# A change to a kernel

A Trainium2 kernel in Tile. Each change is traced through the code before it is run; then its result is given, and at the end why.

## The inputs

From the reference program:

~~~python
D_MODEL = 1024
BATCH = 1
SEQ = 1024
DEPTH = 1
CHUNK = 64
W_LRU = D_MODEL
LRU_HEADS = 16
LRU_HEAD_DIM = W_LRU // LRU_HEADS
CONV_WIDTH = 4
LRU_C = 8.0
W_POOL = D_MODEL
POOL_WINDOWS = (2, 4, 8, 16)
POOL_GROUPS = len(POOL_WINDOWS)
POOL_GROUP_DIM = W_POOL // POOL_GROUPS
LN_EPS = 1e-5
DEEPNORM_ALPHA = (2.0 * DEPTH) ** 0.25
DEEPNORM_BETA = (8.0 * DEPTH) ** -0.25
IN_WIDTH = 2 * W_LRU + 2 * W_POOL + 2 * D_MODEL
kernel_name = "hybrid_rglru_multiscale_pool_gated"
_drawn_inputs = setup_inputs
def setup_inputs(seed: int = 0) -> dict:
    key = jax.random.key(seed)
    ks = jax.random.split(key, 20)
    f32 = jnp.float32
    x = jax.random.normal(ks[0], (BATCH, SEQ, D_MODEL), f32)
    w_in = jax.random.normal(ks[1], (DEPTH, D_MODEL, IN_WIDTH), f32) * D_MODEL ** -0.5
    b_in = 0.01 * jax.random.normal(ks[2], (DEPTH, IN_WIDTH), f32)
    conv_w = jax.random.normal(ks[3], (DEPTH, CONV_WIDTH, W_LRU), f32) * CONV_WIDTH ** -0.5
    conv_b = 0.01 * jax.random.normal(ks[4], (DEPTH, W_LRU), f32)
    w_rgate = jax.random.normal(ks[5], (DEPTH, LRU_HEADS, LRU_HEAD_DIM, LRU_HEAD_DIM), f32) * LRU_HEAD_DIM ** -0.5
    b_rgate = 0.01 * jax.random.normal(ks[6], (DEPTH, W_LRU), f32)
    w_igate = jax.random.normal(ks[7], (DEPTH, LRU_HEADS, LRU_HEAD_DIM, LRU_HEAD_DIM), f32) * LRU_HEAD_DIM ** -0.5
    b_igate = 0.01 * jax.random.normal(ks[8], (DEPTH, W_LRU), f32)
    a_c = jax.random.uniform(ks[9], (DEPTH, W_LRU), f32, 0.9, 0.999)
    sig = a_c ** (1.0 / LRU_C)
    lru_lambda = jnp.log(sig) - jnp.log1p(-sig)
    w_pool = jax.random.normal(ks[10], (DEPTH, POOL_GROUPS, POOL_GROUP_DIM, POOL_GROUP_DIM), f32) * POOL_GROUP_DIM ** -0.5
    b_pool = 0.01 * jax.random.normal(ks[11], (DEPTH, W_POOL), f32)
    pool_scale = 1.0 + 0.1 * jax.random.normal(ks[12], (DEPTH, W_POOL), f32)
    w_proj_a = jax.random.normal(ks[13], (DEPTH, W_LRU, D_MODEL), f32) * (W_LRU ** -0.5 * DEEPNORM_BETA)
    w_proj_b = jax.random.normal(ks[14], (DEPTH, W_POOL, D_MODEL), f32) * (W_POOL ** -0.5 * DEEPNORM_BETA)
    w_out = jax.random.normal(ks[15], (DEPTH, D_MODEL, D_MODEL), f32) * (D_MODEL ** -0.5 * DEEPNORM_BETA)
    b_out = 0.01 * jax.random.normal(ks[16], (DEPTH, D_MODEL), f32)
    ln_gain = 1.0 + 0.02 * jax.random.normal(ks[17], (DEPTH, D_MODEL), f32)
    ln_bias = 0.02 * jax.random.normal(ks[18], (DEPTH, D_MODEL), f32)
    return {"x": x, "w_in": w_in, "b_in": b_in, "conv_w": conv_w, "conv_b": conv_b,
            "w_rgate": w_rgate, "b_rgate": b_rgate, "w_igate": w_igate, "b_igate": b_igate,
            "lru_lambda": lru_lambda, "w_pool": w_pool, "b_pool": b_pool, "pool_scale": pool_scale,
            "w_proj_a": w_proj_a, "w_proj_b": w_proj_b, "w_out": w_out, "b_out": b_out,
            "ln_gain": ln_gain, "ln_bias": ln_bias}
def setup_inputs(seed=0):
    import zlib
    import numpy as np
    out = dict(_drawn_inputs(seed))
    spreads = {}
    factors = {'b_in': 8.0,
     'conv_b': 8.0,
     'w_rgate': 2.686,
     'b_rgate': 200.0,
     'b_igate': 200.0,
     'b_pool': 8.0,
     'pool_scale': 6.966,
     'b_out': 6.838,
     'ln_gain': 23.812,
     'ln_bias': 24.028}
    for name, (base, spread) in spreads.items():
        noise = np.random.default_rng([zlib.crc32(name.encode()), seed]).standard_normal(out[name].shape)
        drawn = base * np.exp(spread * noise) if base else spread * noise
        out[name] = __import__('jax').numpy.asarray(drawn.astype(out[name].dtype))
    for name, factor in factors.items():
        out[name] = (out[name] * factor).astype(out[name].dtype)
    return out
~~~

## The kernel

This version passes the check below.

~~~python
from contextlib import ExitStack
import concourse.bass as bass
import concourse.tile as tile
from concourse import mybir
from concourse._compat import with_exitstack
F32 = mybir.dt.float32
F32R = mybir.dt.float32r
AF = mybir.ActivationFunctionType
ALU = mybir.AluOpType
P = 128
S = 1024
D = 1024
NK = D // P
H = 512
ALPHA = 2.0 ** 0.25
LRU_C = 8.0
EPS = 1e-5
WINDOWS = (2, 4, 8, 16)
PAD = 16
WARM = 8
NW = 14
NWORK = 10
FIRST = 100000
AHEAD = 500
C_BIN = 0
C_CONVB = 48
C_CONVW = 56
C_BR = 88
C_BI = 96
C_LAM = 104
C_BP = 112
C_PS = 120
NPC = 128
@with_exitstack
def layer_kernel(ctx: ExitStack, tc: tile.TileContext, xq, x, w_in, par, wg, w_pool, wpa, wpb, w_out, rows, out):
    nc = tc.nc
    def pool(name, bufs, space=None):
        kw = {} if space is None else {"space": space}
        return ctx.enter_context(tc.tile_pool(name=name, bufs=bufs, **kw))
    const = pool("const", 1)
    xpool = pool("xpool", 28)
    wpool = pool("wpool", NW)
    kpool = pool("kpool", NWORK)
    epool = pool("epool", 4)
    gpool = pool("gpool", 2)
    psum = pool("psum", 8, bass.MemoryType.PSUM)
    dram = pool("dram", 8, bass.MemoryType.DRAM)
    def xt(name, dt=F32R, shape=(P, 2, H)):
        return xpool.tile(list(shape), dt, tag="x", name=name)
    def wt(name, dt=F32R, shape=(P, 2, H)):
        return wpool.tile(list(shape), dt, tag="w", name=name)
    def kt(name, dt=F32, w=S):
        return kpool.tile([P, w], dt, tag="k", name=name)
    def et(name):
        return epool.tile([P, H], F32, tag="e", name=name)
    def bank(name):
        return psum.tile([P, H], F32, tag="ps", name=name)
    ctx.enter_context(tc.manual_schedule(engines={mybir.EngineType.PE, mybir.EngineType.Pool}))
    HALF = [slice(0, H), slice(H, S)]
    V, A = nc.vector, nc.scalar
    par_sb = const.tile([P, NPC], F32, name="par_sb")
    def pcol(base, c):
        return par_sb[:, base + c:base + c + 1]
    def split(raw, hi, lo):
        A.copy(hi, raw)
        V.tensor_tensor(lo, raw, hi.bitcast(F32), ALU.subtract)
    def passes(ps, w, m, first, last):
        (wh, wl), (mh, ml) = w, m
        for i, (a, b) in enumerate(((wh, mh), (wh, ml), (wl, mh))):
            nc.tensor.matmul(ps, a, b, start=first and i == 0, stop=last and i == 2, skip_group_check=True)
    KQ = 4
    class Weights:
        def __init__(self, name, w1, w2):
            self.name, self.out, self.tiles = name, {}, {}
            self.ra, self.rb = wt(f"ra_{name}", F32), wt(f"rb_{name}", F32)
            nc.sync.dma_start(self.ra, w1)
            nc.sync.dma_start(self.rb, w2)
        def pair(self, tag, js):
            hi, lo = self.tiles[tag] = wt(f"{tag}h_{self.name}"), wt(f"{tag}l_{self.name}")
            for i, j in enumerate(js):
                self.out[j] = (hi[:, i, :], lo[:, i, :])
            return hi, lo
        def split(self, tag, raw, js):
            split(raw, *self.pair(tag, js))
        def sums67(self):
            ra, rb = self.ra, self.rb
            self.p23, self.p14 = wt(f"p23_{self.name}", F32), wt(f"p14_{self.name}", F32)
            V.tensor_tensor(self.p14[:, 0, :], rb[:, 0, :], rb[:, 1, :], ALU.add)
            V.tensor_tensor(self.p23[:, 0, :], self.p14[:, 0, :], ra[:, 0, :], ALU.add)
            V.tensor_tensor(self.p23[:, 1, :], ra[:, 0, :], rb[:, 0, :], ALU.add)
        def sum53(self):
            V.tensor_tensor(self.p14[:, 1, :], self.p23[:, 0, :], self.ra[:, 1, :], ALU.add)
        def split4(self):
            hl = wt(f"wd_{self.name}")
            split(self.rb[:, 1, :], hl[:, 0, :], hl[:, 1, :])
            self.out[4] = (hl[:, 0, :], hl[:, 1, :])
        def step(self, js):
            if js == "12":
                self.split("wa", self.ra, (1, 2))
            elif js == "67":
                self.sums67()
                self.split("wb", self.p23, (6, 7))
            elif js == "53":
                self.sum53()
                self.split("wc", self.p14, (5, 3))
            else:
                self.split4()
    def product(ps, w, X, j, first, last):
        for q in range(KQ):
            sl = slice(q * P, (q + 1) * P)
            passes(ps, (w[j][0][:, sl], w[j][1][:, sl]), X[j][q], first and q == 0, last and q == KQ - 1)
    class Group:
        def __init__(self, name, w, X, *takes):
            self.name, self.w, self.X, self.takes = name, w, X, takes
        def mul(self, ps, j, first, last):
            product(ps, self.w, self.X, j, first, last)
        def copied(self, n, ps):
            t = et(f"{n}_{self.name}")
            with tc.high_priority(offset=FIRST):
                A.copy(t, ps)
            return t
        def take(self, i, *args):
            with tc.high_priority(offset=FIRST):
                self.takes[i](*args)
        def m1(self):
            self.a = bank(f"a_{self.name}")
            self.mul(self.a, 1, True, False)
            self.t1 = self.copied("m1", self.a)
        def m2(self):
            e = bank(f"e_{self.name}")
            self.mul(e, 2, True, True)
            self.take(0, e, self.t1)
        def m6(self):
            self.mul(self.a, 6, False, False)
            self.u2 = self.copied("u2", self.a)
        def m7(self):
            self.c = bank(f"c_{self.name}")
            self.mul(self.c, 7, True, False)
            self.t7 = self.copied("m7", self.c)
        def m5(self):
            self.mul(self.a, 5, False, False)
            self.take(3, self.a, self.t7)
        def m4(self):
            self.mul(self.c, 4, False, True)
            self.take(2, self.c, self.u2)
        def m3(self):
            self.mul(self.a, 3, False, True)
            self.take(1, self.a)
        def sums(self, between):
            self.m7()
            between()
            self.a = bank(f"a_{self.name}")
            self.mul(self.a, 6, True, False)
            self.u2 = self.copied("u2", self.a)
            self.m4()
            self.m5()
        def rest1(self):
            b = bank(f"b_{self.name}")
            self.mul(b, 1, True, True)
            self.t1 = self.copied("m1", b)
            with tc.high_priority(offset=FIRST):
                self.takes[4](self.t1)
        def rest3(self):
            self.mul(self.a, 3, False, True)
            self.take(1, self.a, self.t1)
    XA, ZA, XB, ZB, GA, GB = (8 * i for i in range(6))
    order = [("G", 0)]
    for c in range(6):
        order += [("A", c), ("G", c + 1)]
    order += [("A", 6), ("G", 7), ("A", 7)] + [("B", c) for c in range(NK)]
    def blocks_of(kind, c):
        if kind == "A":
            return XA + c, ZA + c
        if kind == "B":
            return XB + c, ZB + c
        sec = GA if c < 4 else GB
        return sec + c % 4, sec + c % 4 + 4
    def weights_steps(i):
        kind, c = order[i]
        n1, n2 = blocks_of(kind, c)
        return Weights(f"{kind}{c}", w_in[n1], w_in[n2])
    def load_group(i):
        with tc.high_priority(offset=AHEAD):
            w = weights_steps(i)
            for js in ("67", "53", "4", "12") if i >= len(order) - 2 else ("12", "67", "4", "53"):
                w.step(js)
        return w.out
    gw = {}
    def load_g(c):
        raw = gpool.tile([P, P], F32, tag="gr", name=f"gr{c}")
        hi = gpool.tile([P, P], F32R, tag="gh", name=f"gh{c}")
        lo = gpool.tile([P, P], F32R, tag="gl", name=f"gl{c}")
        nc.sync.dma_start(raw, wg[c])
        split(raw, hi, lo)
        gw[c] = hi, lo
    HEAD = [slice(0, 64), slice(64, 128)]
    LO, HI = HEAD
    sc_a = const.tile([P, 8], F32, name="sc_a")
    sc_t = const.tile([P, 8], F32, name="sc_t")
    nps = const.tile([P, 8], F32, name="nps")
    def both(t, m1):
        for sl in HALF:
            V.tensor_tensor(t[:, sl], t[:, sl], m1, ALU.add)
    y_d = {n: dram.tile([NK, P, S], F32, tag=f"y{n}", name=f"y{n}") for n in "ab"}
    def negative(c):
        return HALF[1 if c < KQ else 0]
    def store_y(n, c, y):
        nc.sync.dma_start(y_d[n][c], y)
    def summed(name, *terms):
        t = dram.tile([KQ, P, H], F32, tag=name, name=name)
        nc.gpsimd.dma_start(t, terms[0])
        for u in terms[1:]:
            add_to(t, u)
        return t
    def add_to(t, u):
        nc.gpsimd.dma_start(t, u, accum_op=ALU.add, max_dma_last_dim=2048)
    def weight_sums(n, w):
        a11, a12, a21, a22 = (w[KQ * i:KQ * i + KQ, :, KQ * k:KQ * k + KQ, :].rearrange("n p k m -> n p (k m)")
                              for i in range(2) for k in range(2))
        p1 = summed(f"p1{n}", a21, a22)
        p2 = summed(f"p2{n}", a11, p1)
        src["w", n] = {1: a11, 2: a12, 4: a22, 5: p1, 6: p2, 7: summed(f"p3{n}", a11, a21),
                       3: summed(f"p4{n}", a12, p2)}
    def input_sums1(n):
        b11, b12 = (y_d[n][0:KQ, :, sl] for sl in HALF)
        t1 = summed(f"t1{n}", b11, b12)
        src["x", n] = {1: b11, 5: t1, 7: summed(f"t3{n}", b12), 6: summed(f"t2{n}", t1), 4: summed(f"t4{n}", t1)}
    def input_sums2(n):
        b21, b22 = (y_d[n][KQ:, :, sl] for sl in HALF)
        for j in (6, 7, 4):
            add_to(src["x", n][j], b22)
        add_to(src["x", n][4], b21)
        src["x", n].update({2: b21, 3: b22})
    src = {}
    def a_outputs(c):
        xp, zt = kt(f"xp{c}", w=S + 3), kt(f"z{c}")
        V.memset(xp[:, 0:3], 0.0)
        def c11(ps, m1):
            V.scalar_tensor_tensor(xp[:, 3:3 + H], ps, pcol(C_BIN + XA, c), m1, ALU.add, ALU.add)
        def c12(ps, rest=None):
            if rest is None:
                A.activation(xp[:, 3 + H:], ps, AF.Identity, bias=pcol(C_BIN + XA, c))
            else:
                V.scalar_tensor_tensor(xp[:, 3 + H:], ps, pcol(C_BIN + XA, c), rest, ALU.add, ALU.add)
        def c21(ps, u2):
            V.tensor_tensor(zt[:, HALF[0]], ps, u2, ALU.add)
        def c22(ps, m7):
            V.tensor_tensor(zt[:, HALF[1]], ps, m7, ALU.add)
        def c2(m1):
            both(zt, m1)
        return (xp, zt), (c11, c12, c21, c22, c2)
    def a_front(c, xp, zt):
        xc = kt(f"xc{c}")
        V.tensor_scalar(xc, xp[:, 0:S], pcol(C_CONVW, 4 * c), pcol(C_CONVB, c), ALU.mult, ALU.add)
        for j in range(1, 4):
            V.scalar_tensor_tensor(xc, xp[:, j:j + S], pcol(C_CONVW, 4 * c + j), xc, ALU.mult, ALU.add)
        xh, xl = kt(f"xch{c}", F32R), kt(f"xcl{c}", F32R)
        split(xc, xh, xl)
        A.activation(zt, zt, AF.Silu, bias=pcol(C_BIN + ZA, c), scale=-1.0)
        return xc, xh, xl
    def a_gates(c, xc, xh, xl, sz):
        gh, gl = gw[c]
        if c + 1 < NK:
            load_g(c + 1)
        r, i = kt(f"r{c}"), kt(f"i{c}")
        for h in range(2):
            pg = [bank(f"ps_g{c}_{h}_{n}") for n in range(2)]
            for k, (w, m) in enumerate(((gh, xh), (gh, xl), (gl, xh))):
                for n in range(2):
                    nc.tensor.matmul(pg[n], w[HEAD[n], :], m[HEAD[n], HALF[h]], start=k == 0, stop=k == 2)
            for t, half, ps, s, cb in ((r, LO, pg[0], LO, C_BR), (r, HI, pg[1], HI, C_BR),
                                       (i, LO, pg[0], HI, C_BI), (i, HI, pg[1], LO, C_BI)):
                A.activation(t[half, HALF[h]], ps[s], AF.Sigmoid, bias=par_sb[s, cb + c:cb + c + 1])
        a = kt(f"a{c}")
        A.activation(a, r, AF.Exp, scale=sc_a[:, c:c + 1])
        t = r
        A.activation(t, r, AF.Tanh, scale=sc_t[:, c:c + 1])
        V.tensor_tensor(i, i, xc, ALU.mult)
        V.scalar_tensor_tensor(i, a, 1.0, i, ALU.add, ALU.mult)
        V.scalar_tensor_tensor(a, a, 1.0, t, ALU.add, ALU.mult)
        V.tensor_scalar(a, a, -1.0, 1.0, ALU.mult, ALU.add)
        A.activation(t, t, AF.Sqrt)
        V.tensor_tensor(i, i, t, ALU.mult)
        hs = t
        V.tensor_tensor_scan(hs, a, i, 0.0, ALU.mult, ALU.add)
        V.tensor_tensor(hs, hs, sz, ALU.mult)
        A.mul(hs[:, negative(c)], hs[:, negative(c)], -1.0)
        store_y("a", c, hs)
        if c == KQ - 1:
            input_sums1("a")
            weight_sums("a", wpa)
            weight_sums("b", wpb)
        elif c == NK - 1:
            input_sums2("a")
    sg_d = {sec: dram.tile([NK, P, S], F32, tag=f"sg{sec}", name=f"sg{sec}") for sec in (GA, GB)}
    def g_outputs(sec, d):
        t = [kt(f"sg{sec}_{d + 4 * i}") for i in range(2)]
        def done(i, h, src, scale):
            A.activation(t[i][:, HALF[h]], src, AF.Sigmoid, bias=pcol(C_BIN + sec, d + 4 * i), scale=scale)
        def c11(ps, m1):
            V.tensor_tensor(t[0][:, HALF[0]], ps, m1, ALU.add)
        def c12(ps, rest=None):
            if rest is not None:
                V.tensor_tensor(rest, ps, rest, ALU.add)
                ps = rest
            done(0, 1, ps, 1.0)
        def c21(ps, u2):
            V.tensor_tensor(t[1][:, HALF[0]], ps, u2, ALU.add)
        def c22(ps, m7):
            V.tensor_tensor(t[1][:, HALF[1]], ps, m7, ALU.add)
        def store(i):
            nc.sync.dma_start(sg_d[sec][d + 4 * i], t[i])
        def finish():
            done(0, 0, t[0][:, HALF[0]], 1.0)
            store(0)
            A.activation(t[1], t[1], AF.Sigmoid, bias=pcol(C_BIN + sec, d + 4), scale=-1.0)
            store(1)
        def plain(i, ps):
            for h in range(2):
                done(i, h, ps[h], 1.0)
            store(i)
        def c2(m1):
            both(t[1], m1)
        finish.plain = plain
        return finish, (c11, c12, c21, c22, c2)
    rcnt = const.tile([P, PAD], F32, name="rcnt")
    for t in range(PAD):
        nc.gpsimd.memset(rcnt[:, t:t + 1], 1.0 / (t + 1))
    mixed = [None] * NK
    szb = [None] * NK
    def b_outputs(c):
        xp, zt = kt(f"xbp{c}", w=S + PAD), kt(f"zb{c}")
        V.memset(xp[:, 0:PAD], 0.0)
        def c11(ps, m1):
            V.scalar_tensor_tensor(xp[:, PAD:PAD + H], ps, pcol(C_BIN + XB, c), m1, ALU.add, ALU.add)
        def c12(ps, rest=None):
            if rest is None:
                A.activation(xp[:, PAD + H:], ps, AF.Identity, bias=pcol(C_BIN + XB, c))
            else:
                V.scalar_tensor_tensor(xp[:, PAD + H:], ps, pcol(C_BIN + XB, c), rest, ALU.add, ALU.add)
        def c21(ps, u2):
            V.tensor_tensor(zt[:, HALF[0]], ps, u2, ALU.add)
        def c22(ps, m7):
            V.tensor_tensor(zt[:, HALF[1]], ps, m7, ALU.add)
        def c2(m1):
            both(zt, m1)
        return (xp, zt), (c11, c12, c21, c22, c2)
    def b_front(c, xp, zt):
        win = WINDOWS[c // 2]
        cur, step, lo = xp, 1, 0
        n = 0
        while step < win:
            nxt = kt(f"sum{n}_{c}", w=S + PAD)
            lo += step
            V.tensor_tensor(nxt[:, lo:], cur[:, lo:], cur[:, lo - step:S + PAD - step], ALU.add)
            cur, step, n = nxt, step * 2, n + 1
        m = cur[:, PAD:]
        e = win - 1
        V.tensor_tensor(m[:, 0:e], m[:, 0:e], rcnt[:, 0:e], ALU.mult)
        V.tensor_tensor(m[:, 0:e], m[:, 0:e], xp[:, PAD:PAD + e], ALU.subtract)
        V.scalar_tensor_tensor(m[:, e:], m[:, e:], 1.0 / win, xp[:, PAD + e:], ALU.mult, ALU.subtract)
        mh, ml = kt(f"mixh{c}", F32R), kt(f"mixl{c}", F32R)
        split(m, mh, ml)
        mixed[c] = (mh, ml)
        A.activation(zt, zt, AF.Silu, bias=pcol(C_BIN + ZB, c), scale=-1.0)
        szb[c] = zt
    wp = {}
    def load_wp(g):
        raw = epool.tile([P, 2, 2 * P], F32, tag="e", name=f"wpr{g}")
        hl = wt(f"wp{g}")
        nc.sync.dma_start(raw, w_pool[g].rearrange("(k p) d -> p k d", p=P))
        r2 = raw.rearrange("p k d -> p (k d)")
        split(r2, hl[:, 0, :], hl[:, 1, :])
        wp[g] = hl
    def b_pool(g):
        hl = wp[g]
        for m in range(2):
            c = 2 * g + m
            y = szb[c]
            for h in range(2):
                ps = bank(f"ps_pool{c}_{h}")
                for k in range(2):
                    sl = slice(k * 2 * P + m * P, k * 2 * P + (m + 1) * P)
                    mh, ml = mixed[2 * g + k]
                    passes(ps, (hl[:, 0, sl], hl[:, 1, sl]), (mh[:, HALF[h]], ml[:, HALF[h]]), k == 0, k == 1)
                V.scalar_tensor_tensor(y[:, HALF[h]], ps, pcol(C_BP, c), y[:, HALF[h]], ALU.add, ALU.mult)
            for sl in HALF:
                A.mul(y[:, sl], y[:, sl], nps[:, c:c + 1] if sl == negative(c) else pcol(C_PS, c))
            store_y("b", c, y)
        if g == 1:
            input_sums1("b")
    begin = ctx.enter_context(ExitStack())
    begin.enter_context(tc.manual_schedule(engines={mybir.EngineType.DVE, mybir.EngineType.Activation}))
    begin.enter_context(tc.high_priority(offset=FIRST))
    warm = kt("warm", F32R, H)
    V.memset(warm.bitcast(F32), 0.0)
    psw = bank("ps_warm")
    for i in range(WARM):
        nc.tensor.matmul(psw, warm[:, 0:P], warm, start=True, stop=True)
    first = blocks_of(*order[0])
    wr, wh, wl = [[f(f"{t}{n}") for n in range(2)] for t, f in
                  (("w0r", lambda n: wt(n, F32)), ("w0h", wt), ("w0l", wt))]
    xr = [[kt(f"xr{q}_{i}", F32) for i in range(2)] for q in range(KQ)]
    x13 = [[xt(f"x13{t}{q}") for t in "hl"] for q in range(KQ)]
    x2 = [xt(f"x2_{q}") for q in range(KQ)]
    xb = [xt(f"xb_{q}") for q in range(KQ)]
    def w0_part(t, n, a, b):
        return t[n].rearrange("p h (k m) -> p h k m", m=P)[:, :, a:b, :]
    def dma_w0(n, a, b):
        nc.sync.dma_start(w0_part(wr, n, a, b), w_in[first[n]].rearrange("p (h k) m -> p h k m", h=2)[:, :, a:b, :])
    def split_w0(n, a, b):
        split(*(w0_part(t, n, a, b) for t in (wr, wh, wl)))
    def dma_x(q, i, sl=slice(0, S)):
        nc.sync.dma_start(xr[q][i][:, sl], xq[q, i][:, sl])
    def quarter(q, kh, h):
        if kh == h:
            return x13[q][0][:, kh, :], x13[q][1][:, kh, :]
        t = x2[q] if kh else xb[q]
        return t[:, 0, :], t[:, 1, :]
    raws = {(0, 0): (0, 0), (1, 1): (0, 1), (0, 1): (1, 0), (1, 0): (1, 1)}
    def split_x(q, kh, h):
        i, p = raws[kh, h]
        split(xr[q][i][:, HALF[p]], *quarter(q, kh, h))
    ps0 = [[bank(f"ps_s{n}_{h}") for h in range(2)] for n in range(2)]
    def mm0(q, kh, h, n):
        sl = slice(q * P, (q + 1) * P)
        passes(ps0[n][h], (wh[n][:, kh, sl], wl[n][:, kh, sl]), quarter(q, kh, h),
               q == 0 and kh == h, q == KQ - 1 and kh != h)
    dma_w0(0, 0, 1)
    dma_x(0, 0, HALF[0])
    dma_w0(1, 0, 1)
    dma_x(0, 0, HALF[1])
    dma_x(0, 1, HALF[0])
    dma_x(0, 1, HALF[1])
    dma_w0(0, 1, KQ)
    dma_x(1, 0)
    dma_w0(1, 1, KQ)
    dma_x(1, 1)
    for q in range(2, KQ):
        dma_x(q, 0)
        dma_x(q, 1)
    nc.sync.dma_start(par_sb, par)
    X = {j: [None] * KQ for j in range(1, 8)}
    t13, t24 = [None] * KQ, [None] * KQ
    for q in range(KQ):
        X[1][q], X[2][q], X[3][q] = quarter(q, 0, 0), quarter(q, 1, 0), quarter(q, 1, 1)
    x57 = [[xt(f"x57{t}{q}") for t in "hl"] for q in range(KQ)]
    x64 = [[xt(f"x64{t}{q}") for t in "hl"] for q in range(KQ)]
    for q in range(KQ):
        for i, (a, b) in enumerate(((5, 6), (7, 4))):
            X[a][q] = (x57[q][0][:, i, :], x57[q][1][:, i, :])
            X[b][q] = (x64[q][0][:, i, :], x64[q][1][:, i, :])
    def hi(raw, t):
        A.copy(t, raw)
    def lo(raw, t, u):
        V.tensor_tensor(u, raw, t.bitcast(F32), ALU.subtract)
    def sum57(q):
        t13[q] = xt(f"t13_{q}", F32)
        r = xr[q][0].rearrange("p (i s) -> p i s", i=2)
        V.tensor_tensor(t13[q], r, xr[q][1][:, HALF[0]].unsqueeze(1).to_broadcast((P, 2, H)), ALU.subtract)
    def hi57(q):
        hi(t13[q], x57[q][0])
    def lo57(q):
        lo(t13[q], *x57[q])
    def sum6(q):
        t24[q] = wt(f"t24_{q}", F32)
        V.scalar_tensor_tensor(t24[q][:, 0, :], t13[q][:, 0, :], -1.0, xr[q][0][:, HALF[1]], ALU.mult, ALU.subtract)
    def sum4(q):
        V.scalar_tensor_tensor(t24[q][:, 1, :], t24[q][:, 0, :], -1.0, xr[q][1][:, HALF[1]], ALU.mult, ALU.subtract)
    def hi64(q, i):
        hi(t24[q][:, i, :], x64[q][0][:, i, :])
    def lo64(q, i):
        lo(t24[q][:, i, :], *(t[:, i, :] for t in x64[q]))
    def parts(q, between=None):
        r = xr[q][0].rearrange("p (i s) -> p i s", i=2)
        todo = [(r, *x13[q])] + [(xr[q][raws[p][0]][:, HALF[raws[p][1]]], *quarter(q, *p)) for p in ((0, 1), (1, 0))]
        if between is not None:
            split(*todo.pop(0))
            between()
        for raw, t, u in todo:
            hi(raw, t)
        for raw, t, u in todo:
            lo(raw, t, u)
        for kh, h in ((0, 0), (1, 1), (0, 1), (1, 0)):
            for n in range(2):
                mm0(q, kh, h, n)
    def each(f, qs, *a):
        for q in qs:
            f(q, *a)
    split_w0(0, 0, 1)
    for kh, h in ((0, 0), (1, 1), (0, 1), (1, 0)):
        split_x(0, kh, h)
        mm0(0, kh, h, 0)
        if kh == h == 0:
            split_w0(1, 0, 1)
        mm0(0, kh, h, 1)
    split_w0(0, 1, KQ)
    parts(1, lambda: split_w0(1, 1, KQ))
    w = weights_steps(1)
    lower, upper = (0, 1), (2, 3)
    each(sum57, lower)
    parts(2)
    each(hi57, lower)
    each(lo57, lower)
    parts(3)
    hi(w.ra, w.pair("wa", (1, 2))[0])
    each(sum57, upper)
    lo(w.ra, *w.tiles["wa"])
    w.sums67()
    w.sum53()
    each(hi57, upper)
    each(lo57, upper)
    w.split("wc", w.p14, (5, 3))
    w.split("wb", w.p23, (6, 7))
    each(sum6, lower)
    each(sum6, upper)
    outs = g_outputs(GA, 0)[0]
    tiles0, takes0 = a_outputs(0)
    g = Group("A0", w.out, X, *takes0)
    f5 = bank("f_A0")
    each(hi64, lower, 0)
    g.m1()
    g.m2()
    outs.plain(0, ps0[0])
    g.mul(f5, 5, True, False)
    t5 = g.copied("m5", f5)
    outs.plain(1, ps0[1])
    each(lo64, lower, 0)
    w.split4()
    g.m7()
    g.mul(f5, 3, False, True)
    each(hi64, upper, 0)
    each(lo64, upper, 0)
    V.tensor_tensor(t5, t5, g.t7, ALU.add)
    each(sum4, lower)
    each(hi64, lower, 1)
    each(lo64, lower, 1)
    each(sum4, upper)
    g.m6()
    each(hi64, upper, 1)
    each(lo64, upper, 1)
    g.take(1, f5, g.u2)
    g.take(3, g.a, t5)
    g.m4()
    begin.close()
    lam = par_sb[:, C_LAM:C_LAM + 8]
    sp = const.tile([P, 8], F32, name="sp")
    y = const.tile([P, 8], F32, name="sp_y")
    z = const.tile([P, 8], F32, name="sp_z")
    z2 = const.tile([P, 8], F32, name="sp_z2")
    acc = const.tile([P, 8], F32, name="sp_acc")
    nl = const.tile([P, 8], F32, name="sp_nl")
    nc.vector.tensor_scalar(nl, lam, -1.0, None, ALU.mult)
    nc.vector.tensor_tensor(y, lam, nl, ALU.min)
    nc.scalar.activation(y, y, AF.Exp)
    nc.vector.tensor_scalar(z, y, 2.0, None, ALU.add)
    nc.vector.reciprocal(z, z)
    nc.vector.tensor_tensor(z, z, y, ALU.mult)
    nc.vector.tensor_tensor(z2, z, z, ALU.mult)
    nc.vector.memset(acc, 2.0 / 19.0)
    for n in range(17, 0, -2):
        nc.vector.tensor_tensor(acc, acc, z2, ALU.mult)
        nc.vector.tensor_scalar(acc, acc, 2.0 / n, None, ALU.add)
    nc.vector.tensor_tensor(acc, acc, z, ALU.mult)
    nc.vector.scalar_tensor_tensor(sp, nl, 0.0, acc, ALU.max, ALU.add)
    nc.vector.tensor_scalar(nps, par_sb[:, C_PS:C_PS + 8], -1.0, None, ALU.mult)
    nc.vector.tensor_scalar(sc_a, sp, -LRU_C, None, ALU.mult)
    nc.vector.tensor_scalar(sc_t, sp, 0.5 * LRU_C, None, ALU.mult)
    load_g(0)
    prev_m3 = prev_end = None
    due, last, ends, W = {}, [], [], {}
    for i in range(1, len(order)):
        kind, c = order[i]
        if i + 1 < len(order):
            W[i + 1] = load_group(i + 1)
        if kind == "B" and c % 2 == 1:
            load_wp(c // 2)
        if i == 1:
            tiles = tiles0
        elif kind == "A":
            tiles, takes = a_outputs(c)
        elif kind == "B":
            tiles, takes = b_outputs(c)
        else:
            finish, takes = g_outputs(GA if c < 4 else GB, c % 4)
        if i > 1:
            g = Group(f"{kind}{c}", W.pop(i), X, *takes)
        def between():
            for f in due.pop(i, []):
                f()
            if prev_m3:
                prev_m3()
            if prev_end:
                prev_end()
        if i == 1:
            prev_m3 = None
        elif i >= len(order) - 2:
            g.sums(between)
            prev_m3 = None
            last.append(g)
        else:
            g.m1()
            g.m7()
            between()
            g.m6()
            g.m2()
            g.m4()
            g.m5()
            if kind == "B" and order[i - 1][0] == "A":
                for f in due.pop(i + 1, []):
                    f()
            prev_m3 = g.m3
        if kind == "A":
            def prev_end(c=c, tiles=tiles, i=i):
                front = a_front(c, *tiles)
                due.setdefault(i + 2, []).append(lambda: a_gates(c, *front, tiles[1]))
        elif kind == "B":
            def prev_end(c=c, tiles=tiles, i=i):
                b_front(c, *tiles)
                if c % 2 == 1:
                    due.setdefault(i + 2, []).append(lambda: b_pool(c // 2))
        else:
            prev_end = finish
        if i >= len(order) - 2:
            ends.append(prev_end)
            prev_end = None
    merge = ctx.enter_context(ExitStack())
    merge.enter_context(tc.manual_schedule(engines={mybir.EngineType.DVE, mybir.EngineType.Activation, mybir.EngineType.SP}))
    merge.enter_context(tc.high_priority(offset=FIRST))
    steps = [(n, j) for n in "ab" for j in (1, 2, 6, 7, 5, 4, 3)]
    ops, sgs = {}, {}
    def load(i):
        if i >= len(steps):
            return
        n, j = steps[i]
        ops[i] = []
        for t in "xw":
            for k in range(2):
                raw = wt(f"{t}{n}{j}r{k}", F32)
                nc.sync.dma_start(raw, src[t, n][j][2 * k:2 * k + 2].rearrange("g p c -> p g c"))
                ops[i].append((raw,))
    def cast(i, k):
        if i >= len(steps):
            return
        raw, = ops[i][k]
        high, low = ops[i][k] = [xt(f"o{p}{i}_{k}") for p in "hl"]
        if k >= 2 and steps[i][1] in (2, 6):
            A.mul(high, raw, -1.0)
            V.scalar_tensor_tensor(low, raw, -1.0, high.bitcast(F32), ALU.mult, ALU.subtract)
        else:
            split(raw, high, low)
    DONE = {2: (0, 0), 5: (KQ, 1), 4: (KQ, 0), 3: (0, 1)}
    def load_sg(i):
        if i >= len(steps) or steps[i][1] not in DONE:
            return
        n, j = steps[i]
        d, h = DONE[j]
        sgs[i] = []
        for k in range(2):
            t = xt(f"sgl{n}{j}_{k}", F32)
            nc.sync.dma_start(t, sg_d[GA if n == "a" else GB][d + 2 * k:d + 2 * k + 2, :, HALF[h]].rearrange("g p c -> p g c"))
            sgs[i] += [t[:, 0, :], t[:, 1, :]]
    sums, mh, ml = {}, {}, {}
    HOMES = {2: (kt, kt), 5: (kt, xt), 4: (xt, wt), 3: (xt, xt)}
    def of(t, d, h):
        return t[d // 2, h][:, d % 2, :]
    def split_m(j, d, h):
        if d % 2 == 0:
            for k, t in enumerate((mh, ml)):
                f = HOMES[j][k]
                t[d // 2, h] = f(f"m{k}{d}{h}", F32R) if f is not kt else f(f"m{k}{d}{h}", F32R).rearrange("p (g s) -> p g s", g=2)
        sign = 1.0 if d < KQ else -1.0
        A.mul(of(mh, d, h), of(sums, d, h), sign)
        V.scalar_tensor_tensor(of(ml, d, h), of(sums, d, h), sign, of(mh, d, h).bitcast(F32), ALU.mult, ALU.subtract)
    wo = {}
    def load_wo(e, k):
        raw = et(f"wor{e}_{k}")
        nc.sync.dma_start(raw, w_out[k * P:(k + 1) * P, e * H:(e + 1) * H])
        hl = wt(f"wo{e}_{k}") if e == 0 else xt(f"wo{e}_{k}")
        split(raw, hl[:, 0, :], hl[:, 1, :])
        wo[e, k] = (hl[:, 0, :], hl[:, 1, :])
    load(0)
    load(1)
    parts6 = [getattr(g, f) for f in ("rest1", "m2", "rest3") for g in last]
    for k, f in enumerate(parts6):
        f()
        if k >= 2:
            cast(0, k - 2)
    ends[0]()
    banks, later = {}, []
    def flush():
        while later:
            later.pop(0)()
    for i, (n, j) in enumerate(steps):
        load_sg(i + 1)
        load(i + 2)
        if (n, j) == ("a", 7):
            b_pool(3)
            input_sums2("b")
        if j == 1:
            a, c, m1, um = [[None] * KQ for _ in range(4)]
        X_, W_ = ([(hi_[:, k, :], lo_[:, k, :]) for hi_, lo_ in ops[i][o:o + 2] for k in range(2)] for o in (0, 2))
        for g in range(KQ):
            if j == 1:
                a[g] = bank(f"pa_{n}{g}")
            elif j == 7:
                c[g] = bank(f"pc_{n}{g}")
            ps = a[g] if j in (1, 6, 5, 3) else c[g] if j != 2 else bank(f"pe_{n}{g}")
            for q in range(KQ):
                sl = slice(q * P, (q + 1) * P)
                passes(ps, (W_[g][0][:, sl], W_[g][1][:, sl]), X_[q],
                       j in (1, 2, 7) and q == 0, j in (2, 4, 3) and q == KQ - 1)
            cast(i + 1, g)
            if j == 1:
                m1[g] = et(f"m1_{n}{g}")
                A.copy(m1[g], ps)
            elif j == 6:
                um[g] = kt(f"um_{n}{g}")
                A.copy(um[g][:, HALF[0]], ps)
            elif j == 7:
                A.copy(um[g][:, HALF[1]], ps)
            if j in DONE:
                d, h = DONE[j]
                d += g
                if j == 3:
                    t, u = ps, et(f"c12_{n}{g}") if n == "b" else None
                else:
                    t = u = m1[g] if j == 2 else um[g][:, HALF[h]]
                    V.tensor_tensor(t, ps, t, ALU.add)
                if n == "a":
                    if d % 2 == 0:
                        sums[d // 2, h] = xt(f"m{d}{h}", F32)
                    V.tensor_tensor(of(sums, d, h), t, sgs[i][g], ALU.mult)
                else:
                    V.tensor_tensor(u, t, sgs[i][g], ALU.mult)
                    if j == 3:
                        V.tensor_tensor(of(sums, d, h), of(sums, d, h), u, ALU.add)
                        split_m(j, d, h)
                    else:
                        add_to(of(sums, d, h), u)
                        flush()
                        later.append(lambda j=j, d=d, h=h: split_m(j, d, h))
            if n == "b" and j in (6, 7):
                load_wo(0, (0 if j == 6 else KQ) + g)
        if n == "a" and j == 1:
            ends[1]()
        if n == "b" and j == 3:
            flush()
    merge.close()
    for k in range(NK):
        load_wo(1, k)
    rb = []
    for i in range(3):
        t = xt(f"row{i}", F32, (P, S))
        nc.sync.dma_start(t, rows[i:i + 1, :].to_broadcast((P, D)))
        rb.append(t)
    b_row, g_row, be_row = rb
    zt, stats = [], []
    for s in range(NK):
        t = xt(f"z{s}", F32, (P, S))
        nc.sync.dma_start(t, x[s * P:(s + 1) * P, :])
        V.scalar_tensor_tensor(t, t, ALPHA, b_row, ALU.mult, ALU.add)
        zt.append(t)
        stats.append(const.tile([P, 4 if s == NK - 1 else 2, 6], F32, name=f"stats{s}"))
    eps = const.tile([P, 1], F32, name="eps")
    nc.gpsimd.memset(eps, EPS)
    def o_mm(ps, s, e, ks, sl=slice(0, H)):
        for k in ks:
            wh, wl = (w[:, sl] for w in wo[e, k])
            h, c = divmod(s * P, H)
            a, b = (of(t, k, h)[:, c:c + P] for t in (mh, ml))
            for i, (l, r) in enumerate(((a, wh), (a, wl), (b, wh))):
                nc.tensor.matmul(ps, l, r, start=(k == 0 and i == 0), stop=(k == NK - 1 and i == 2))
    def o_evac(ps, s, lo, hi):
        w = D // stats[s].shape[1]
        nc.vector.tensor_tensor(zt[s][:, lo:hi], ps, zt[s][:, lo:hi], ALU.add)
        for c in range(lo, hi, w):
            nc.vector.bn_stats(stats[s][:, c // w, :], zt[s][:, c:c + w])
    def o_norm(s):
        mv = const.tile([P, 2], F32, name=f"mv{s}")
        sd = const.tile([P, 1], F32, name=f"sd{s}")
        nc.vector.bn_aggr(mv, stats[s])
        nc.scalar.activation(sd, mv[:, 1:2], AF.Sqrt, bias=eps)
        sls = [slice(e * H, (e + 1) * H) for e in range(2)]
        for sl in sls:
            nc.vector.scalar_tensor_tensor(zt[s][:, sl], zt[s][:, sl], mv[:, 0:1], g_row[:, sl], ALU.subtract, ALU.mult)
        nc.vector.reciprocal(sd, sd)
        for sl in sls:
            nc.vector.scalar_tensor_tensor(zt[s][:, sl], zt[s][:, sl], sd, be_row[:, sl], ALU.mult, ALU.add)
            nc.sync.dma_start(out[s * P:(s + 1) * P, sl], zt[s][:, sl])
    for s in range(NK):
        ps = bank(f"ps_o{s}_0")
        o_mm(ps, s, 0, range(NK))
        o_evac(ps, s, 0, H)
    for s in range(NK - 1):
        ps = bank(f"ps_o{s}_1")
        o_mm(ps, s, 1, range(NK))
        o_evac(ps, s, H, D)
        o_norm(s)
    s = NK - 1
    for w in (slice(0, H // 2), slice(H // 2, H)):
        ps = bank(f"ps_o{s}_1_{w.start}")[:, 0:H // 2]
        o_mm(ps, s, 1, range(NK), w)
        o_evac(ps, s, H + w.start, H + w.stop)
    o_norm(s)
def kernel(x, w_in, b_in, conv_w, conv_b, w_rgate, b_rgate, w_igate, b_igate, lru_lambda, w_pool, b_pool,
           pool_scale, w_proj_a, w_proj_b, w_out, b_out, ln_gain, ln_bias):
    import numpy as np
    import concourse.bacc as bacc
    from concourse.bass_utils import run_bass_kernel_spmd
    f = np.float32
    x2 = np.asarray(x)[0]
    def blocks(w):
        w = np.asarray(w)
        return np.ascontiguousarray(w.reshape(NK, P, -1, P).transpose(2, 1, 0, 3))
    def cols(v):
        return np.asarray(v).reshape(-1, P).T
    par = np.zeros((P, NPC), f)
    par[:, C_BIN:C_BIN + 48] = cols(b_in[0])
    par[:, C_CONVB:C_CONVB + 8] = cols(conv_b[0])
    par[:, C_CONVW:C_CONVW + 32] = np.asarray(conv_w[0]).reshape(4, NK, P).transpose(2, 1, 0).reshape(P, 32)
    par[:, C_BR:C_BR + 8] = cols(b_rgate[0])
    par[:, C_BI:C_BI + 8] = np.roll(cols(b_igate[0]), 64, axis=0)
    par[:, C_LAM:C_LAM + 8] = cols(lru_lambda[0])
    par[:, C_BP:C_BP + 8] = cols(b_pool[0])
    par[:, C_PS:C_PS + 8] = cols(pool_scale[0])
    wr, wi = (np.asarray(w[0]).reshape(NK, 2, 64, 64) for w in (w_rgate, w_igate))
    wg = np.ascontiguousarray(np.concatenate(
        [np.concatenate([wr[:, 0], wi[:, 0]], axis=2), np.concatenate([wi[:, 1], wr[:, 1]], axis=2)], axis=1))
    rows = np.stack([np.asarray(b_out[0]), np.asarray(ln_gain[0]), np.asarray(ln_bias[0])])
    xt = x2.T.reshape(2, 4, P, 2, H)
    xq = np.stack([np.stack([xt[0, :, :, 0], xt[1, :, :, 1]], axis=2), np.stack([xt[0, :, :, 1], xt[1, :, :, 0]], axis=2)], axis=1)
    arrays = {
        "xq": np.ascontiguousarray(xq).reshape(4, 2, P, S),
        "x": np.ascontiguousarray(x2),
        "w_in": blocks(w_in[0]),
        "par": par,
        "wg": wg,
        "w_pool": np.ascontiguousarray(w_pool[0]),
        "wpa": blocks(w_proj_a[0]),
        "wpb": blocks(w_proj_b[0]),
        "w_out": np.ascontiguousarray(w_out[0]),
        "rows": rows,
    }
    nc = bacc.Bacc("TRN2", target_bir_lowering=False, num_devices=1, dynamic_dma_scratch_size=2048)
    args = [nc.dram_tensor(f"in_{n}", a.shape, mybir.dt.from_np(a.dtype), kind="ExternalInput").ap()
            for n, a in arrays.items()]
    o = nc.dram_tensor("out_0", (S, D), F32, kind="ExternalOutput")
    with tile.TileContext(nc) as tc:
        layer_kernel(tc, *args, o.ap())
    r = run_bass_kernel_spmd(nc, [{f"in_{n}": a for n, a in arrays.items()}], core_ids=[0])
    return r.results[0]["out_0"].reshape(1, S, D)
~~~

## The check

Each version is built for the chip and then run in the instruction-level simulator with its race detector on. The run must end, and the outputs must be finite and agree with the reference within bounds. A version can fail by a data race, a semaphore race, a deadlock, NaN or inf, wrong values, a read of memory that it has not written, or a refusal by the build. The simulator fills memory that was never written with NaN and refuses most reads of bytes that still belong to an earlier tile. Tile gives a tile its slot at its first write; tiles of one tag take their slots in the order in which the code first writes them, while other ready work may be reordered; a deadlock over slots is found when the kernel is built. The race detector takes semaphore waits and drains, with what follows from them, as order. Queue order serves between TensorE's matmuls and transposes, except in the row-tile case below; on another engine it does not order a compute instruction's write after an earlier compute instruction's read, whatever the distance. It also counts as data races, when nothing orders them, two engines on one PSUM bank and 32-partition quadrant, reads included; two matmuls from different row tiles of one tiling mode into one bank and quadrant; and two Pool instructions in which different Q7 cores both read or both write the same 16 partitions, the cores being counted from each operand's start partition. A wait on an engine's compute instruction covers its earlier compute instructions. Most reads of SBUF or PSUM bytes last written under another tensor's name are refused, padding included.

## Change 1, to the kernel above

~~~diff
--- before.py
+++ after.py
@@ -359,6 +359,8 @@
         V.tensor_tensor(m[:, 0:e], m[:, 0:e], rcnt[:, 0:e], ALU.mult)
         V.tensor_tensor(m[:, 0:e], m[:, 0:e], xp[:, PAD:PAD + e], ALU.subtract)
         V.scalar_tensor_tensor(m[:, e:], m[:, e:], 1.0 / win, xp[:, PAD + e:], ALU.mult, ALU.subtract)
+        return m
+    def b_front2(c, m, zt):
         mh, ml = kt(f"mixh{c}", F32R), kt(f"mixl{c}", F32R)
         split(m, mh, ml)
         mixed[c] = (mh, ml)
@@ -616,18 +618,19 @@
                 due.setdefault(i + 2, []).append(lambda: a_gates(c, *front, tiles[1]))
         elif kind == "B":
             def prev_end(c=c, tiles=tiles, i=i):
-                b_front(c, *tiles)
+                b_front2(c, b_front(c, *tiles), tiles[1])
                 if c % 2 == 1:
                     due.setdefault(i + 2, []).append(lambda: b_pool(c // 2))
         else:
             prev_end = finish
         if i >= len(order) - 2:
-            ends.append(prev_end)
+            ends.append((c, *tiles))
             prev_end = None
     merge = ctx.enter_context(ExitStack())
     merge.enter_context(tc.manual_schedule(engines={mybir.EngineType.DVE, mybir.EngineType.Activation, mybir.EngineType.SP}))
     merge.enter_context(tc.high_priority(offset=FIRST))
-    steps = [(n, j) for n in "ab" for j in (1, 2, 6, 7, 5, 4, 3)]
+    steps = [("a", j) for j in (1, 2, 6, 5, 3, 7, 4)] + [("b", j) for j in (1, 2, 6, 7, 5, 4, 3)]
+    KEEP = {"a": {6: 0, 5: 1}, "b": {6: 0, 7: 1}}
     ops, sgs = {}, {}
     def load(i):
         if i >= len(steps):
@@ -649,12 +652,13 @@
             V.scalar_tensor_tensor(low, raw, -1.0, high.bitcast(F32), ALU.mult, ALU.subtract)
         else:
             split(raw, high, low)
-    DONE = {2: (0, 0), 5: (KQ, 1), 4: (KQ, 0), 3: (0, 1)}
+    DONE = {("a", 2): (0, 0), ("a", 7): (KQ, 1), ("a", 4): (KQ, 0), ("a", 3): (0, 1),
+            ("b", 2): (0, 0), ("b", 5): (KQ, 1), ("b", 4): (KQ, 0), ("b", 3): (0, 1)}
     def load_sg(i):
-        if i >= len(steps) or steps[i][1] not in DONE:
+        if i >= len(steps) or steps[i] not in DONE:
             return
         n, j = steps[i]
-        d, h = DONE[j]
+        d, h = DONE[n, j]
         sgs[i] = []
         for k in range(2):
             t = xt(f"sgl{n}{j}_{k}", F32)
@@ -686,8 +690,7 @@
         f()
         if k >= 2:
             cast(0, k - 2)
-    ends[0]()
-    banks, later = {}, []
+    later = []
     def flush():
         while later:
             later.pop(0)()
@@ -711,16 +714,21 @@
                 passes(ps, (W_[g][0][:, sl], W_[g][1][:, sl]), X_[q],
                        j in (1, 2, 7) and q == 0, j in (2, 4, 3) and q == KQ - 1)
             cast(i + 1, g)
+            if n == "a" and j in (6, 5):
+                c_, xp_, zt_ = ends[0 if j == 6 else 1]
+                if g == 0:
+                    m_ = b_front(c_, xp_, zt_)
+                elif g == 3:
+                    b_front2(c_, m_, zt_)
             if j == 1:
                 m1[g] = et(f"m1_{n}{g}")
                 A.copy(m1[g], ps)
-            elif j == 6:
-                um[g] = kt(f"um_{n}{g}")
-                A.copy(um[g][:, HALF[0]], ps)
-            elif j == 7:
-                A.copy(um[g][:, HALF[1]], ps)
-            if j in DONE:
-                d, h = DONE[j]
+            elif j in KEEP[n]:
+                if j == 6:
+                    um[g] = wt(f"um_{n}{g}", F32, (P, S)) if n == "a" else kt(f"um_{n}{g}")
+                A.copy(um[g][:, HALF[KEEP[n][j]]], ps)
+            if (n, j) in DONE:
+                d, h = DONE[n, j]
                 d += g
                 if j == 3:
                     t, u = ps, et(f"c12_{n}{g}") if n == "b" else None
@@ -742,8 +750,6 @@
                         later.append(lambda j=j, d=d, h=h: split_m(j, d, h))
             if n == "b" and j in (6, 7):
                 load_wo(0, (0 if j == 6 else KQ) + g)
-        if n == "a" and j == 1:
-            ends[1]()
         if n == "b" and j == 3:
             flush()
     merge.close()
~~~

### Trace

1. The diff, hunk by hunk.
- `b_front` is cut after the window mean and returns `m`. New `b_front2(c, m, zt)` does the `mixh`/`mixl` split (tag "k") and the Silu on `zt`.
- `prev_end` for kind B calls both halves; `ends` now holds `(c, xp, zt)` tuples.
- `steps` for "a" becomes 1, 2, 6, 5, 3, 7, 4; "b" is unchanged. `KEEP` names which partial goes to which half of `um`.
- `DONE` is keyed by `(n, j)`; `load_sg` follows it.
- `ends[0]()` and `banks` go away.
- `b_front`/`b_front2` run inside "a" steps 6 (c = 6) and 5 (c = 7), at g = 0 and g = 3.
- `um` for "a" moves from tag "k" to tag "w", shape (P, S) F32.
- `ends[1]()` after step 0 goes away.

2. Does the new order still give the right products? Bank `a[g]` collects j = 1, 6, 5, 3, starting at j = 1 and stopping at j = 3. After 6 it holds U2 = M1+M6, copied to half 0 of `um` (`KEEP["a"][6] = 0`). After 5 it holds U2+M5, copied to half 1. After 3 it is C12, with `("a", 3): (0, 1)`. Then `c[g]` starts at j = 7 holding M7, and `t = um[g][:, HALF[1]]` plus `ps` gives U2+M5+M7, which was C22 before, at (4, 1). At j = 4, `c` is M7+M4; adding half 0 gives C21 at (4, 0). All four agree with the old sums.

3. PSUM flags: `j in (1, 2, 7) and q == 0` still starts each bank's chain, and stops fall at 2, 4, 3. j = 5 now follows j = 6 directly on `a[g]`, while ACT copies U2 out of it. The page on PSUM in the Trainium skill allows a synchronised read of a partial sum in mid-group, and warns that unsynchronised access to one bank and quadrant collides. Here Tile tracks the copy and the next matmul on one tile, so the next matmul waits for the copy.

4. Bank count: 8. Steps 0 and 1 take four `pa_a` and four `pe_a`. At index 5, `b_pool(3)` takes four, which the drained `pe_a` can supply; `pc_a` takes four, with `pa_a` released by the multiplies of index 4. `pa_b` at index 7 finds the pool banks read. No bank waits for a later instruction.

5. Tag "w", 14 slots: can the four `um` tiles block the loads? At index 2, `load(4)` comes first: live are the raws of ops 3 (4), ops 4 (4) and `wp3` (1), 9 in all; ops 2 raws were cast in index 1. Each `cast(3, g)` precedes `um[g]`, so the worst is 9+4 = 13. Index 3: ops 4, ops 5, `um`, `wp3` = 13. Index 4: ops 5, ops 6, the same, 13. Index 5: `load(7)` comes before `b_pool(3)` and needs ops 6 + ops 7 + 4 + 1 = 13. Index 6: ops 7, ops 8, `um` = 12. The last reads of `um` are the multiplies of index 6, while `load_wo(0, ...)` begins at index 9. One slot is spare throughout.

6. Tag "x", 28 slots, is tight: two sets of cast tiles (16), up to 8 `sums`, 2+2 `sgl`. Were the DONE positions to move earlier, the SP queue could block. Old "a" indices with an output: 2, 5, 4, 3 at 1, 4, 5, 6. New: 2, 3, 7, 4 at 1, 4, 5, 6. The sequence of first writes under the tag is therefore the same as before, two `sgl` and two `sums` each time.

7. Tag "k", 10 slots. `xbp6`, `zb6`, `xbp7`, `zb7` live on into index 2: 4. For c = 6 the window is 16, so four `sum` tiles: at most 8, plus `mixh6`, `mixl6` = 10 even without any release. At index 3 live are `xbp7`, `zb6`, `zb7`, `mixh6`, `mixl6` = 5; four sums make 9, and of these only the last matters when `mixh7`/`mixl7` come. Earlier sums and `xbp6` are released by earlier DVE instructions. `m` is a view of `sum3` and stays held between g = 0 and g = 3, because the split is still an accessor; no k tile is written in between, `um` being in "w". Those moved tiles end at index 5, before `um_b` at index 9.

8. Does `b_pool(3)` see its operands? It runs at `(n, j) == ("a", 7)`, index 5. `mixed[6]`/`szb[6]` are set at index 2, `mixed[7]`/`szb[7]` at index 3, and `wp[3]` in the main loop. Both `xp` and `zt` were finished in `parts6`, where `rest1`, `m2`, `rest3` apply takes 4, 0 and 1. All writes precede the reads under the same names.

9. The later `input_sums2("b")`: `load(7)` at index 5 is ahead of it and needs `src["x", "b"][1]`, which is b11, stored by `b_pool(0)` and `b_pool(1)`. `load(8)` at index 6 needs key 2, set by the update at index 5. `load(9)` for j = 6 at index 7 follows the accumulating DMAs; the DMA page of the Trainium skill says only completion semaphores order them, and Tile's dependency on the DRAM tile supplies that wait.

10. In-order queues: at index 2 g = 3, ACT runs the cast of `mixh6`, then Silu, then the copy of `um[3]`. The mix copy waits for DVE's `b_front`, issued at g = 0 and dependent only on finished tiles. PE's j = 5 on `a[3]` waits for that ACT copy. On SP, `store_y("b", 6/7)` waits for `b_pool`, whose inputs need nothing behind it on SP. No cycle appears.

11. Names and operands: `banks` has no other reader; `c_`, `xp_`, `zt_`, `m_` do not shadow the lists `c`, `a`. For "a" j = 3, `t = ps` with one PSUM input and an SBUF `sgs[i][g]`, and `u` stays unused. At j = 7 one operand is PSUM, the other SBUF. `um` at 4096 bytes equals the existing w size, so no pool grows.

12. Weighing: no fault remains. The riskiest new access is `um` in "w" against the two-step-ahead loads; the count of 13 in 14 slots closes it, with `cast(3, g)` ahead of each `um[g]`. The tight x pool keeps its old write sequence. The forecast is that the version passes.

Verdict before the run: it passes the check (chance of passing: 88 in 100).

### Result

The version passed the check.

## Why change 1 passed

A near version deadlocked:

~~~text
DeadlockException: Deadlock detected!
Tile sum1_7_4336 (needed by I-4337, InstTensorTensor from kernel.py::355) is waiting for a slot of tag 'k' of pool 'kpool' (bufs=10); all of that tag's slots are held by mixh6_4298, mixl6_4299, sum0_7_4334, um_a0_4244, um_a1_4262, um_a2_4280, um_a3_4303, xbp7_3816, zb6_3726, zb7_3817.
If the tiles on a line above must be live at the same time, raise bufs= for their tag or give some of them another tag.
  line 854, in kernel: with tile.TileContext(nc) as tc:
~~~

From that version to this one:

~~~diff
--- before.py
+++ after.py
@@ -630,5 +630,6 @@
     merge.enter_context(tc.manual_schedule(engines={mybir.EngineType.DVE, mybir.EngineType.Activation, mybir.EngineType.SP}))
     merge.enter_context(tc.high_priority(offset=FIRST))
-    steps = [(n, j) for n in "ab" for j in (1, 2, 6, 7, 5, 4, 3)]
+    steps = [("a", j) for j in (1, 2, 6, 5, 3, 7, 4)] + [("b", j) for j in (1, 2, 6, 7, 5, 4, 3)]
+    KEEP = {"a": {6: 0, 5: 1}, "b": {6: 0, 7: 1}}
     ops, sgs = {}, {}
     def load(i):
@@ -652,10 +653,11 @@
         else:
             split(raw, high, low)
-    DONE = {2: (0, 0), 5: (KQ, 1), 4: (KQ, 0), 3: (0, 1)}
+    DONE = {("a", 2): (0, 0), ("a", 7): (KQ, 1), ("a", 4): (KQ, 0), ("a", 3): (0, 1),
+            ("b", 2): (0, 0), ("b", 5): (KQ, 1), ("b", 4): (KQ, 0), ("b", 3): (0, 1)}
     def load_sg(i):
-        if i >= len(steps) or steps[i][1] not in DONE:
+        if i >= len(steps) or steps[i] not in DONE:
             return
         n, j = steps[i]
-        d, h = DONE[j]
+        d, h = DONE[n, j]
         sgs[i] = []
         for k in range(2):
@@ -696,5 +698,5 @@
         load_sg(i + 1)
         load(i + 2)
-        if (n, j) == ("a", 4):
+        if (n, j) == ("a", 7):
             b_pool(3)
             input_sums2("b")
@@ -713,5 +715,5 @@
                        j in (1, 2, 7) and q == 0, j in (2, 4, 3) and q == KQ - 1)
             cast(i + 1, g)
-            if n == "a" and j in (6, 7):
+            if n == "a" and j in (6, 5):
                 c_, xp_, zt_ = ends[0 if j == 6 else 1]
                 if g == 0:
@@ -722,11 +724,10 @@
                 m1[g] = et(f"m1_{n}{g}")
                 A.copy(m1[g], ps)
-            elif j == 6:
-                um[g] = kt(f"um_{n}{g}")
-                A.copy(um[g][:, HALF[0]], ps)
-            elif j == 7:
-                A.copy(um[g][:, HALF[1]], ps)
-            if j in DONE:
-                d, h = DONE[j]
+            elif j in KEEP[n]:
+                if j == 6:
+                    um[g] = wt(f"um_{n}{g}", F32, (P, S)) if n == "a" else kt(f"um_{n}{g}")
+                A.copy(um[g][:, HALF[KEEP[n][j]]], ps)
+            if (n, j) in DONE:
+                d, h = DONE[n, j]
                 d += g
                 if j == 3:
~~~

The place most likely to break is slot supply while the last two B chunks finish inside the "a" product. `b_front` for chunk 7 runs at index 3, when tag "k" (`NWORK = 10`) already holds `xbp7`, `zb6`, `zb7`, `mixh6` and `mixl6`. In the near version four `um_a` tiles also sat there: 5 + 4 + `sum0_7` = 10, exactly the holders printed. `sum1_7` needs an eleventh slot. `sum0_7` is released only after `sum1_7` reads it, `um_a` is read only by later adds and multiplies on DVE, and `mixh6`/`mixl6`/`zb6` wait for `b_pool(3)`.

The deciding line is `um[g] = wt(f"um_{n}{g}", F32, (P, S)) if n == "a" else kt(f"um_{n}{g}")`. It leaves "k" with 5 held plus the window sums, and earlier sums release in turn. Tag "w" bears the load: at indices 3 to 5, eight raws, `wp3` and four `um` make 13 of 14.

In the kernel before the change, both `ends` calls preceded step 2, so the sums were gone before `um` appeared. The rule, that live tiles of one tag cannot exceed `bufs`, comes from the message. The reordered steps keep the sums right through `KEEP` and `DONE`. Whether the order alone would have cleared the deadlock was not run.

On a chip. No chip run of this version is shown, and a pass in the simulator leaves that open.

The trace in hindsight. The forecast was right. Steps 5 and 7 decided it: `um` leaves "k" and fits in "w". Step 5 is false in "so the worst is 9+4 = 13" for index 2 if the count goes by code order: each `cast(3, g)`, which gives up a raw, comes before `um[g]`, so in that count the peak there is 9. Its "One slot is spare throughout" holds, in that count, only as at least one: exactly one is spare at indices 3 to 5, while index 2 has five spare and index 6 two. Step 7's counts of 10 and 9 recount correctly. Its "Those moved tiles end at index 5" is false if it means `um`, whose last reads are the multiplies of index 6, as step 5 says; it holds for the B tiles, last used by `b_pool(3)` and its stores. The pass settles the slot doubts in "w", "x" and "k", and the queue cycle of step 10, for the simulator. No step rested on left-out lines.

To carry over. When work that needs several tiles of a tag is moved into a later loop step, count every tile of that tag still awaiting a later reader at the new place, and recount the tag that takes any tile moved out of the way.
